# A change to a kernel

A Trainium2 kernel in raw Bass. Each change is traced through the code before it is run; then its result is given, and at the end why.

## The inputs

From the reference program:

~~~python
D_MODEL = 1024
BATCH = 1
SEQ = 2048
DEPTH = 1
A_HEADS = 4
A_DK = 128
A_DV = 128
A_QK = A_HEADS * A_DK
A_WIDTH = A_HEADS * A_DV
CHUNK = 64
B_HEADS = 8
B_KV_HEADS = 2
B_HEAD_DIM = 64
B_GROUP = B_HEADS // B_KV_HEADS
B_WIDTH = B_HEADS * B_HEAD_DIM
B_KV = B_KV_HEADS * B_HEAD_DIM
WINDOW = 128
BLOCK = 128
MIX_WIDTH = A_WIDTH + B_WIDTH
D_FF = -(-8 * D_MODEL // (3 * 256)) * 256
EPS = 1e-6
IN_SIZES = (A_QK, A_QK, A_WIDTH, A_WIDTH, B_WIDTH, B_KV, B_KV)
IN_COLS = sum(IN_SIZES)
SPLITS = tuple(int(s) for s in np.cumsum(IN_SIZES)[:-1])
kernel_name = 'hymba_hgrn2_swa_sink_alibi_block'
_drawn_inputs = setup_inputs
def setup_inputs(seed: int = 0) -> dict:
    key = jax.random.key(seed)
    ks = jax.random.split(key, 13)
    f32 = jnp.float32
    nrm = lambda k, shape, scale: jax.random.normal(k, shape, f32) * scale
    return {
        'x': jax.random.normal(ks[0], (BATCH, SEQ, D_MODEL), f32),
        'ln1_g': 1.0 + nrm(ks[1], (DEPTH, D_MODEL), 0.02),
        'w_in': nrm(ks[2], (DEPTH, D_MODEL, IN_COLS), D_MODEL ** -0.5),
        'lb_logits': nrm(ks[3], (DEPTH + 1, A_QK), 0.1),
        'hgrn_norm_g': 1.0 + nrm(ks[4], (DEPTH, A_WIDTH), 0.02),
        'attn_sinks': nrm(ks[5], (DEPTH, B_HEADS), 0.5),
        'attn_norm_g': 1.0 + nrm(ks[6], (DEPTH, B_WIDTH), 0.02),
        'w_out': nrm(ks[7], (DEPTH, MIX_WIDTH, D_MODEL), MIX_WIDTH ** -0.5),
        'ln2_g': 1.0 + nrm(ks[8], (DEPTH, D_MODEL), 0.02),
        'w_gate': nrm(ks[9], (DEPTH, D_MODEL, D_FF), D_MODEL ** -0.5),
        'w_up': nrm(ks[10], (DEPTH, D_MODEL, D_FF), D_MODEL ** -0.5),
        'w_down': nrm(ks[11], (DEPTH, D_FF, D_MODEL), D_FF ** -0.5),
        'final_g': 1.0 + nrm(ks[12], (D_MODEL,), 0.02),
    }
def setup_inputs(seed=0):
    import zlib
    import numpy as np
    out = dict(_drawn_inputs(seed))
    spreads = {}
    factors = {'lb_logits': 8.0,
     'hgrn_norm_g': 8.0,
     'attn_sinks': 3.336,
     'attn_norm_g': 4.602,
     'ln2_g': 4.975,
     'final_g': 2.888}
    for name, (base, spread) in spreads.items():
        noise = np.random.default_rng([zlib.crc32(name.encode()), seed]).standard_normal(out[name].shape)
        drawn = base * np.exp(spread * noise) if base else spread * noise
        out[name] = __import__('jax').numpy.asarray(drawn.astype(out[name].dtype))
    for name, factor in factors.items():
        out[name] = (out[name] * factor).astype(out[name].dtype)
    return out
~~~

## The kernel

This version passes the check below. Parts that the changes do not touch are left out, as marked.

~~~python
from contextlib import ExitStack
import concourse.bass as bass
from concourse import mybir
F32 = mybir.dt.float32
F32R = mybir.dt.float32r
I32 = mybir.dt.int32
ALU = mybir.AluOpType
ACT = mybir.ActivationFunctionType
AX_X = mybir.AxisListType.X
P = 128
T = 512
TB = T // P
CHUNK = 64
NCH = T // CHUNK
HEADS = 4
KV = 2
PAIRS = 4
BLOCK = 128
EPS = 1e-6
MASKED = -1e30
STEPS = PAIRS * TB
IN_GROUPS = 22
Q_SLOT = (2, 3, 8, 13)
F_SLOT = (4, 9, 14, 18)
# ... lines 25 to 31 stand in the diff
BV_TURN = 2
SWA_SUM, SWA_MUL = 21, 22
# ... lines 34 to 39 stand in the diff
    if slot == 1:
        return 2688
    if slot in Q_SLOT:
        return 2048 + P * Q_SLOT.index(slot)
# ... lines 44 to 46 left out
    for a, first in enumerate(F_SLOT):
# ... lines 48 to 50 left out
def head_at(slot, offset):
    return F_SLOT.index(slot - offset) if slot - offset in F_SLOT else None
def step_at(slot, first):
    return slot - first if 0 <= slot - first < STEPS else None
def is_first(n):
    return isinstance(n, int) and n == 0
def block_program(nc, x, ln1_g, w_in, lb_logits, hgrn_norm_g, attn_sinks, attn_norm_g, w_out, ln2_g,
                  w_gate, w_up, w_down, final_g, out):
    S, D = x.shape[1], x.shape[2]
    FF = w_gate.shape[2]
    NSB = S // T
    KD = D // P
    KF = FF // P
# ... lines 64 to 67 left out
    OUT_B = OUT_A + A_UNITS
    FFN0 = OUT_B + CS - 4
    DOWN0 = FFN0 + 2 * KF
    UNITS = DOWN0 + CS * ND
    assert DOWN_PARTS[1] == 8
    assert UNITS % 2 == 0 and DOWN0 % 2 == 0 and FFN0 % 2 == 0 and (2 * ND) % 2 == 0
    UH = UNITS // 2
# ... lines 75 to 80 left out
    w_out_k = w_out.rearrange("o (k p) n -> (o p) k n", p=P)
# ... lines 82 to 84 left out
    with ExitStack() as ctx:
        def sb(name, shape, dt=F32):
            return ctx.enter_context(nc.sbuf_tensor(name, shape, dt))
        def sem(name):
            return ctx.enter_context(nc.semaphore(name))
        def sems(name, n):
            return [sem(f"{name}{i}") for i in range(n)]
        h = sb("h", [P, KD, T])
        uhi = sb("uhi", [P, KD, T], F32R)
# ... lines 94 to 97 left out
        xs = [sb(f"xs{i}", [P, D]) for i in range(2)]
        os_ = [sb(f"os{i}", [P, D]) for i in range(2)]
# ... lines 100 to 102 left out
        g1row = sb("g1row", [P, D])
# ... lines 104 to 106 left out
        dist0 = sb("dist0", [P, 2 * BLOCK])
        ident = sb("ident", [P, P])
        ones = sb("ones", [P, CHUNK])
        causal = sb("causal", [P, P])
        g2 = sb("g2", [P, KD]); gf = sb("gf", [P, KD])
        ga = sb("ga", [P, HEADS]); gb = sb("gb", [P, PAIRS])
        lbl = sb("lbl", [P, 2, HEADS]); lbs = sb("lbs", [P, 4, HEADS])
# ... lines 114 to 120 stand in the diff
        snrm = sb("snrm", [P, TB]); srnrm = sb("srnrm", [P, TB])
        mx = sb("mx", [P, 2]); nm = sb("nm", [P, 2, 2]); nms = sb("nms", [P, 2])
        es = sb("es", [P, 2]); rs = sb("rs", [P, 2, 2]); den = sb("den", [P, 2]); rd = sb("rd", [P, 2])
        act_at = nc.sbuf_base
        act_at = (act_at + 31) // 32 * 32
        ctx.enter_context(nc.sbuf_tensor("arena", [P, 2 * KF, T], F32))
        ahi = nc.alloc_sbuf_tensor_at("ahi", [P, KF, T], F32R, offset=act_at)
        alo = nc.alloc_sbuf_tensor_at("alo", [P, KF, T], F32R, offset=act_at + KF * T * 4)
        yhi, ylo = ahi, alo
        free_tiles = [act_at + 4 * T * k for k in list(range(KD, KF)) + list(range(KF + KD, 2 * KF))]
        if len(free_tiles) < 28:
            extra = ctx.enter_context(nc.sbuf_tensor("extra", [P, 28 - len(free_tiles), T], F32))
            base = nc.sbuf_base - 4 * T * (28 - len(free_tiles))
# ... lines 134 to 143 left out
        qT = [tile(f"qT{i}") for i in range(PAIRS)]
        pr = [tile(f"pr{i}") for i in range(2)]
        pT = [tile(f"pT{i}") for i in range(2)]
# ... lines 147 to 153 stand in the diff
        factors = os_[1][:, 0:T]
        sacc = os_[0]
        M = [ctx.enter_context(nc.psum_tensor(f"M{i}", [P, T], F32)) for i in range(4)]
# ... lines 157 to 169 stand in the diff
        s_lo = sems("s_lo", 2)
        s_group = sem("s_group")
        s_dpart = sem("s_dpart")
        s_xss = sem("s_xss")
        s_xroot = sem("s_xroot")
        s_xr = sem("s_xr")
        s_xn = sem("s_xn")
        s_ptr0 = sem("s_ptr0")
        s_xh = sems("s_xh", 4)
# ... lines 179 to 185 left out
        s_xuhi = sem("s_xuhi")
# ... lines 187 to 208 left out
        s_oT = sem("s_oT")
# ... lines 210 to 217 left out
        s_yblo = sem("s_yblo")
# ... lines 219 to 250 left out
        s_yalo = sem("s_yalo")
# ... lines 252 to 254 left out
        s_gate = sems("s_gate", 2)
        s_up = sems("s_up", 2)
        s_silu = sems("s_silu", 2)
        s_prod = sems("s_prod", 2)
        s_ahi = sems("s_ahi", 2)
        s_alo = sems("s_alo", 2)
        s_h2 = sems("s_h2", 2)
        s_h2sq = sems("s_h2sq", 2)
        s_h2acc = sems("s_h2acc", 2)
        s_fin = sems("s_fin", 2)
# ... lines 265 to 271 stand in the diff
            if slot == 0:
                eng.wait_ge(s_k, it * 4 + 4)
            elif slot == 1:
                eng.wait_ge(s_bvT, it + 1)
            elif slot in Q_SLOT:
                eng.wait_ge(s_q, it * PAIRS + Q_SLOT.index(slot) + 1)
            else:
                eng.wait_ge((s_tf, s_qs, s_iv, s_gs)[part], it * HEADS + a + 1)
        def wait_unit_used(eng, it, n):
            eng.wait_ge(s_group, it * GROUPS + n - 1)
# ... lines 282 to 288 left out
        def _(sp):
            sp.dma_start(g1row[:, :], ln1_g[0, :].partition_broadcast(P)).then_inc(s_g1, 16)
            def load(it, s, k, src, nb=8, dst=None):
# ... lines 292 to 299 stand in the diff
                if half:
                    sp.wait_ge(s_xtr, it * 2 * TB + b + 1)
                else:
                    sp.wait_ge(s_ptr0, it * 2 * TB + 2 * TB)
                sp.dma_start(xh[b], x_half[bass.ds(it * TB + b, 1), half:half + 1, :, :].rearrange("o h p d -> (o h p) d")
                             ).then_inc(s_xh[b], 16)
            def load_in(it, units):
# ... lines 307 to 313 stand in the diff
                             allow_slow_non_contiguous=True).then_inc(s_par, 16)
            sp.dma_start(gf[:, :], final_g.rearrange("(k p) -> p k", p=P),
                         allow_slow_non_contiguous=True).then_inc(s_par, 16)
            for l in range(2):
                sp.dma_start(lbl[:, l, :], lb_logits[l, :].rearrange("(k p) -> p k", p=P),
                             allow_slow_non_contiguous=True).then_inc(s_par, 16)
            sp.dma_start(sinks[:, :], attn_sinks[0, :].partition_broadcast(P)).then_inc(s_par, 16)
# ... lines 321 to 327 stand in the diff
                    load_in(it, (n,))
# ... lines 329 to 336 stand in the diff
                    load_half(it, 1, c - 4)
                    load(it, n % 2, n // 2, w_out_k[:, :, c * P:(c + 1) * P])
                with sp.Fori(0, KF) as j:
                    load(it, 0, j + FFN0 // 2, w_gate_k[:, :, bass.ds(j * P, P)])
                    load(it, 1, j + FFN0 // 2, w_up_k[:, :, bass.ds(j * P, P)])
# ... lines 342 to 348 stand in the diff
                        load(it, m % 2, cc * ND + DOWN0 // 2 + m // 2,
                             w_down_k[:, k0:k0 + nb, bass.ds(cc * 2 * P + half * P, P)], nb)
                if not final:
                    load_in(it + 1, range(SPLIT + 2))
            over_superblocks(sp, prologue, body)
        @block.tensor
        def _(pe):
            mm, tr = nc.tensor.matmul, nc.tensor.transpose
            def product(bank, s, hi, lo, kb, first, last):
                mm(bank, whi[s][:, kb, :], hi, start=first, stop=False)
                mm(bank, whi[s][:, kb, :], lo, start=False, stop=False)
                return mm(bank, wlo[s][:, kb, :], hi, start=False, stop=last)
            def spread(bank, factors, done):
                for b in range(TB):
                    last = mm(bank[:, b * P:(b + 1) * P], factors[:, b:b + 1].broadcast_to([P, P]), ident[:, :],
                              start=True, stop=True)
                last.then_inc(done, 1)
            def sums(bank, squares, done):
# ... lines 367 to 380 stand in the diff
                    wait_group_read(pe, it, slot - 3)
                elif slot < 2:
                    pe.wait_ge(s_h2[slot], it * (KD // 2) + 1)
                pe.wait_ge(s_lo[slot % 2], it * UH + slot // 2 + 1)
                if slot == 0:
                    pe.wait_ge(s_xulo, it * 2 * TB + 2 * TB)
                for k in range(KD):
# ... lines 388 to 406 stand in the diff
                    pe.wait_ge(s_rroot, it * 2)
                for b in range(TB):
                    last = tr(X[1][:, b * P:(b + 1) * P], ivT[:, b * P:(b + 1) * P], ident[:, :])
                last.then_inc(s_vtr, 1)
            def scores(it, i):
# ... lines 412 to 414 left out
                if b == 0:
                    pe.wait_ge(s_q, it * PAIRS + p + 1)
# ... lines 417 to 431 left out
            def pv(it, i):
# ... lines 433 to 435 left out
                if b == 0 and p:
                    pe.wait_ge(s_oT, it * PAIRS + p)
# ... lines 438 to 444 left out
            def iv_turn(it, a):
# ... lines 446 to 453 left out
            def keys(it, a):
# ... lines 455 to 470 left out
            def update(it, a):
# ... lines 472 to 479 left out
            def output(it, a):
# ... lines 481 to 513 left out
            def final_turn(it, b, banks):
                for s in s_fin:
                    pe.wait_ge(s, it * (KD // 2) + KD // 2)
                for half, bank in enumerate(banks):
                    for c in range(4):
                        last = tr(bank[:, c * P:(c + 1) * P], h[:, 4 * half + c, b * P:(b + 1) * P],
                                  ident[:, :])
                    last.then_inc(s_ftr, 1)
            def slots(it, first, end, former=None):
# ... lines 523 to 538 stand in the diff
                    a = head_at(slot, UPDATE)
                    if a is not None:
                        key_turn(it, a)
                    if slot == BV_TURN:
                        v_values(it)
                    if slot == SWA_SUM:
                        pe.wait_ge(s_oacc, it * (PAIRS - 1) + PAIRS - 1)
                        sums(X[1], qT[0], s_ssum)
                    if slot == SWA_MUL:
                        pe.wait_ge(s_srr, it + 1)
                        spread(X[1], srnrm, s_smul)
                    for begin, step in ((SCORE, scores), (P_TURN, p_turn), (PV, pv)):
# ... lines 551 to 557 stand in the diff
                            step(it, a)
                    if former is not None:
                        if slot == FINAL_SUM:
# ... lines 561 to 569 left out
            def out_b(it):
                for c, bank in zip(range(4, CS), (1, 2, 3, 0)):
                    n = OUT_B + c - 4
                    if bank == 1:
                        pe.wait_ge(s_yb, it * PAIRS + PAIRS)
                    if bank == 0:
                        pe.wait_ge(s_xT, it * 2 * TB + 2 * TB)
                    pe.wait_ge(s_lo[n % 2], it * UH + n // 2 + 1)
                    for k in range(KD):
                        last = product(X[bank][:, :], n % 2, yhi[:, k, :], ylo[:, k, :], k, k == 0, k == KD - 1)
                    last.then_inc(s_group, 1)
            def ffn_group(it, jj, n):
                pe.wait_ge(s_lo[n % 2], it * UH + FFN0 // 2 + 2 * jj + n // 2 + 1)
# ... lines 583 to 586 left out
                last.then_inc(s_group, 1)
            def body(it, final):
# ... lines 589 to 602 left out
                with pe.Fori(0, CS // 2) as cc:
                    for half in range(2):
                        pe.wait_ge(s_h2[half], it * (KD // 2) + cc + 1)
                        for part in range(ND):
                            m = half * ND + part
                            pe.wait_ge(s_lo[m % 2], it * UH + DOWN0 // 2 + cc * ND + m // 2 + 1)
# ... lines 609 to 620 left out
                else:
                    final_turn(it, 0, LAST_BANKS[0])
                    final_sum(it)
                    for b in range(1, TB):
                        if b == TB - 1:
# ... lines 626 to 634 stand in the diff
        def _(act):
            A = nc.scalar.activation
# ... lines 637 to 656 stand in the diff
                        act.wait_ge(s_ktr, it * HEADS + a)
                    A(forget[:, :], bank, ACT.Tanh, scale=0.5).then_inc(s_tf, 1)
                if part == 1:
                    if a:
                        act.wait_ge(s_qdec, it * HEADS + a)
                    A(gateq[:, :], bank, ACT.Tanh, scale=0.5).then_inc(s_tq, 1)
                if part == 2:
                    if a:
                        act.wait_ge(s_ivtr, it * HEADS + a)
                    A(ivT[:, :], bank, ACT.Copy).then_inc(s_iv, 1)
                if part == 3:
                    if a >= 2:
                        act.wait_ge(s_yalo, it * HEADS + a - 1)
                    A(gate[a % 2][:, :], bank, ACT.Tanh, scale=0.5).then_inc(s_tg, 1)
            def iv_turn(it, a):
# ... lines 672 to 674 left out
                A(iv[:, :], X[3][:, :], ACT.Copy).then_inc(s_ivt, 1)
            def key_turn(it, a):
# ... lines 677 to 679 left out
                for c in range(2):
                    r = slice(64 * c, 64 * c + 64)
                    A(kstz[r, :, c, :], X[3][r, :].rearrange("p (b k) -> p b k", b=TB),
                      ACT.Copy).then_inc(s_kz, 1)
            def output(it, a):
# ... lines 685 to 687 left out
                A(sqo[:, :], X[2][:, :], ACT.Square).then_inc(s_sq, 1)
# ... lines 689 to 696 left out
            def scores(it, i):
# ... lines 698 to 701 left out
                for par in range(2):
                    half = pr[w][:, par * 256:(par + 1) * 256]
                    A(half, half, ACT.Exp, scale=0.125, bias=nm[:, w, par:par + 1],
                      accum_out=rs[:, w, par:par + 1])
                A(es[:, :], nms[:, :], ACT.Exp).then_inc(s_exp, 1)
            def p_turn(it, i):
# ... lines 708 to 710 left out
                A(pT[i % 2][:, :], X[1][:, :], ACT.Copy).then_inc(s_pT, 1)
            def pv(it, i):
                if i % TB == TB - 1:
                    p = i // TB
                    act.wait_ge(s_oT, it * PAIRS + p + 1)
                    A(qT[p][:, :], oT[p][:, :], ACT.Square).then_inc(s_osq, 1)
            def x_turn(it, j):
                half, b = divmod(j, TB)
                act.wait_ge(s_xtr, it * 2 * TB + j + 1)
                A(h[:, 4 * half:4 * half + 4, b * P:(b + 1) * P],
                  X[0][:, :].rearrange("p (c t) -> p c t", c=4), ACT.Copy).then_inc(s_xT, 1)
            def final_sum(it):
                act.wait_ge(s_nsum, it * 2 + 2)
                act.wait_ge(s_rroot, it * 2 + 1)
                A(nrm[:, :], X[1][:, 0:TB], ACT.Sqrt, scale=1.0 / D, bias=epst[:, 0:1]).then_inc(s_root, 1)
            def final_turn(it, b, banks):
# ... lines 727 to 729 left out
                A(os_[b % 2][:, 0:D // 2], banks[0][:, :], ACT.Copy, scale=rnrm[:, b:b + 1]).then_inc(s_osa, 1)
            def store(it, b):
                act.wait_ge(s_osa, it * TB + b + 2)
                act.wait_ge(s_osb, it * TB + b + 2)
                act.dma_start(out_t[bass.ds(it * TB + b, 1), :, :].rearrange("o p d -> (o p) d"),
# ... lines 735 to 742 stand in the diff
                    if slot < IN_GROUPS:
                        act.wait_ge(s_group, it * GROUPS + slot + 1)
                    if slot == 1:
                        A(ivT[:, :], bank, ACT.Copy).then_inc(s_bvT, 1)
                    if slot == BV_TURN:
                        act.wait_ge(s_vtr, it + 1)
                        act.wait_ge(s_vcar, it + 1)
                        A(vals[:, 1:TB + 1, :], X[1][:, :].rearrange("p (b k) -> p b k", b=TB),
                          ACT.Copy).then_inc(s_vals, 1)
                    if slot in Q_SLOT:
                        A(qT[Q_SLOT.index(slot)][:, :], bank, ACT.Copy).then_inc(s_q, 1)
# ... lines 754 to 762 left out
                    if slot == SWA_SUM:
                        act.wait_ge(s_ssum, it + 1)
                        A(snrm[:, :], X[1][:, 0:TB], ACT.Sqrt, scale=1.0 / (PAIRS * P),
                          bias=epst[:, 0:1]).then_inc(s_sroot, 1)
                    if slot == SWA_MUL:
                        for p in range(PAIRS):
                            act.wait_ge(s_yb, it * PAIRS + p + 1)
                            A(yhi[:, HEADS + p, :], oT[p][:, :], ACT.Copy).then_inc(s_ybhi, 1)
# ... lines 771 to 809 left out
            def body(it, final):
# ... lines 811 to 815 left out
                A(nrm[:, :], X[0][:, 0:TB], ACT.Sqrt, scale=1.0 / D, bias=epst[:, 0:1]).then_inc(s_root, 1)
# ... lines 817 to 833 left out
                else:
                    with act.Fori(0, CS // 2 - 1) as cc:
                        down_his(it, cc, range(2, 2 * ND + 2))
# ... lines 837 to 839 left out
                        final_turn(it, b, LAST_BANKS[b])
                        store(it, b)
# ... lines 842 to 852 stand in the diff
            over_superblocks(act, prologue, body)
        @block.vector
        def _(dve):
            V = nc.vector
            for s in (*s_h2, s_xn, s_osb):
                dve.sem_inc(s, 1)
            def parameters():
# ... lines 860 to 869 left out
                V.tensor_tensor(lbs[:, 2, :], lbs[:, 0, :], f_mul[:, :], ALU.mult).then_inc(s_ini2, 1)
                dve.wait_ge(s_ini2, 6)
                V.tensor_scalar(f_mul[:, :], lbs[:, 2, :], -0.5, 0.5, ALU.mult, ALU.add).then_inc(s_ini2, 1)
                V.tensor_scalar(f_add[:, :], lbs[:, 2, :], 0.5, 0.5, ALU.mult, ALU.add).then_inc(s_ini2, 1)
                V.tensor_scalar(ga[:, :], ga[:, :], 0.5, None, ALU.mult).then_inc(s_ini2, 1)
                V.tensor_scalar(nsinks[:, :], sinks[:, :], -1.0, None, ALU.mult).then_inc(s_ini2, 1)
                V.tensor_copy(causal[:, :].bitcast(I32), causal[:, :]).then_inc(s_ini2, 1)
                dve.wait_ge(s_ini2, 11)
            def make_lo(it, s, k, nb=8):
# ... lines 879 to 889 stand in the diff
                for half in range(2):
                    n = it * 2 * TB + 2 * b + half + 1
# ... lines 892 to 898 stand in the diff
                w = i % 2
                dve.wait_ge(s_exp, it * STEPS + i + 1)
# ... lines 901 to 905 left out
            def scores(it, i):
# ... lines 907 to 914 left out
                for par in range(2):
                    slope = 2.0 ** -(2 * p + par + 1)
                    half = slice(par * 256, (par + 1) * 256)
                    last = V.scalar_tensor_tensor(out=pr[w][:, half], in0=d[:, :], scalar=8.0 * slope,
# ... lines 919 to 962 left out
            def keys(it, a):
# ... lines 964 to 971 left out
            def update(it, a):
# ... lines 973 to 988 left out
            def output(it, a):
# ... lines 990 to 992 left out
                V.scalar_tensor_tensor(out=gate[a % 2][:, :], in0=X[2][:, :], scalar=ga[:, a:a + 1],
                                       in1=gate[a % 2][:, :], op0=ALU.mult, op1=ALU.mult).then_inc(s_y1, 1)
# ... lines 995 to 1000 left out
            def head_mul(it, a):
# ... lines 1002 to 1004 left out
                V.tensor_tensor(gate[a % 2][:, :], gate[a % 2][:, :], X[3][:, :], ALU.mult).then_inc(s_ya, 1)
            def head_lo(it, a):
                dve.wait_ge(s_yahi, it * HEADS + a + 1)
                V.tensor_tensor(ylo[:, a, :], gate[a % 2][:, :], yhi[:, a, :].bitcast(F32),
                                ALU.subtract).then_inc(s_yalo, 1)
# ... lines 1010 to 1013 left out
            def final_turn(it, b, banks):
# ... lines 1015 to 1017 left out
                V.tensor_scalar(os_[b % 2][:, D // 2:D], banks[1][:, :], rnrm[:, b:b + 1], None,
                                ALU.mult).then_inc(s_osb, 1)
            def slots(it, first, end, former=None):
                for slot in range(first, end):
# ... lines 1022 to 1029 stand in the diff
                    if mul is not None:
                        head_mul(it, mul)
                    bank = M[slot % 3][:, :]
                    if slot == 0:
                        dve.wait_ge(s_group, it * GROUPS + 1)
                        dve.wait_ge(s_kcar, it + 1)
                        for g in range(KV):
                            for par in range(2):
                                V.tensor_copy(keyz[64 * par:64 * par + 64, g, par, BLOCK:BLOCK + T],
                                              M[0][64 * g:64 * g + 64, :]).then_inc(s_k, 1)
# ... lines 1040 to 1042 left out
                    if slot == SWA_MUL:
                        dve.wait_ge(s_smul, it + 1)
                        for p in range(PAIRS):
                            dve.wait_ge(s_osq, it * PAIRS + p + 1)
                            V.scalar_tensor_tensor(out=oT[p][:, :], in0=oT[p][:, :], scalar=gb[:, p:p + 1],
                                                   in1=X[1][:, :], op0=ALU.mult, op1=ALU.mult).then_inc(s_yb, 1)
                        for p in range(PAIRS):
                            dve.wait_ge(s_ybhi, it * PAIRS + p + 1)
                            V.tensor_tensor(ylo[:, HEADS + p, :], oT[p][:, :], yhi[:, HEADS + p, :].bitcast(F32),
                                            ALU.subtract).then_inc(s_yblo, 1)
# ... lines 1053 to 1101 left out
            def read_up(it, jj, j):
                done = it * (KF // 2) + jj + 1
# ... lines 1104 to 1131 left out
            def body(it, final):
# ... lines 1133 to 1163 left out
                else:
                    with dve.Fori(0, CS // 2 - 1) as cc:
                        down_los(it, cc, range(2, 2 * ND + 2))
                    down_los(it, CS // 2 - 1, range(2, 2 * ND))
                    dve.wait_ge(s_dpart, (it + 1) * DPARTS)
                    add_block(it, CS // 2 - 1, 1)
                    final_sum(it)
                    for b in range(TB):
# ... lines 1172 to 1185 stand in the diff
        def _(pool):
# ... lines 1187 to 1208 stand in the diff
            pool.wait_ge(s_dst, 1)
            G.affine_select(out=dist[:, :], in_=dist0[:, :], compare_op=ALU.is_ge, fill=MASKED, base=-1,
                            pattern=[[1, 2 * BLOCK]], channel_multiplier=-1).then_inc(s_dst, 1)
            pool.wait_ge(s_dst, 2)
# ... lines 1213 to 1220 stand in the diff
            def key_steps(it, a):
                n = it * HEADS + a
                pool.wait_ge(s_f, n + 1)
                if a:
                    pool.wait_ge(s_a, n)
                G.tensor_tensor(key[:, :], ones[:, 0:1].broadcast_to([P, T]), forget[:, :],
# ... lines 1227 to 1229 left out
                G.tensor_tensor(key[:, :], key[:, :], cuminv[:, :], ALU.mult).then_inc(s_key, 1)
                pool.wait_ge(s_key, n + 1)
                ends = cum[a % 2][:, :].rearrange("p (c t) -> p c t", c=NCH)[:, :, CHUNK - 1:CHUNK]
                G.tensor_tensor(kstate[:, :].rearrange("p (c t) -> p c t", c=NCH),
                                key[:, :].rearrange("p (c t) -> p c t", c=NCH),
                                ends.broadcast_to([P, NCH, CHUNK]), ALU.mult).then_inc(s_kst, 1)
            def normalise(it, i):
                pool.wait_ge(s_rd, it * STEPS + i + 1)
                halves = pr[i % 2][:, :].rearrange("p (h k) -> p h k", h=2)
                G.tensor_tensor(halves, halves, rd[:, :].rearrange("p (h o) -> p h o", o=1)
                                .broadcast_to([P, 2, 2 * BLOCK]), ALU.mult).then_inc(s_prob, 1)
# ... lines 1241 to 1243 left out
            def carry_state(it, a):
# ... lines 1245 to 1248 left out
            def slots(it, first, end):
                for slot in range(first, end):
                    if slot == 0:
                        if not is_first(it):
                            pool.wait_ge(s_score, it * STEPS)
                        copy(keys_all[:, :, 0:BLOCK], keys_all[:, :, T:T + BLOCK]).then_inc(s_kcar, 1)
                        if not is_first(it):
                            pool.wait_ge(s_pv, it * STEPS)
                        copy(vals[:, 0, :], vals[:, TB, :]).then_inc(s_vcar, 1)
# ... lines 1258 to 1274 stand in the diff
                for c in range(KD):
                    pool.wait_ge(s_hsq, it * KD + c + 1)
                    if c == 0:
                        pool.wait_ge(s_out[0], it * 32 + 16)
                        copy(acc, sqs[0][:, :]).then_inc(s_hacc, 1)
                    else:
                        pool.wait_ge(s_hacc, it * KD + c)
                        G.tensor_tensor(acc, acc, sqs[c % 2][:, :], ALU.add).then_inc(s_hacc, 1)
                for c in range(KD):
# ... lines 1284 to 1287 left out
                    else:
                        pool.wait_ge(s_h2acc[(c - 1) % 2], it * (KD // 2) + (c - 1) // 2 + 2)
                        G.tensor_tensor(acc, acc, sqs[c % 2][:, :], ALU.add).then_inc(s_h2acc[c % 2], 1)
# ... lines 1291 to 1311 left out
~~~

## The check

Each version is built for the chip and then run in the instruction-level simulator with its race detector on. The run must end, and the outputs must be finite and agree with the reference within bounds. A version can fail by a data race, a semaphore race, a deadlock, NaN or inf, wrong values, a read of memory that it has not written, or a refusal by the build. The simulator fills memory that was never written with NaN and refuses most reads of bytes that still belong to an earlier tile.

## Change 1, to the kernel above

~~~diff
--- before.py
+++ after.py
@@ -25,7 +25,8 @@
 SPLIT = 7
 OUT_A = 22
 A_UNITS = 4
-A_KS = ((0, 1), (4, 5), (6, 7), (2, 3))
+A_KS = ((0, 1), (2, 4), (5, 6), (3, 7))
+A_PLAN = {22: (0, 1), 23: (2, 4), 24: (5,), 25: (6,), 26: (7, 3)}
 XT_SLOT = 19
 SLOTS = 27
 SCORE, P_TURN, PV = 3, 4, 5
@@ -34,6 +35,11 @@
 KEY_PRODUCTS, V_TURN, KEYS, UPDATE, OUTPUT, NORM_SUM, NORM_MUL = 2, 3, 3, 4, 5, 6, 7
 PREP_PART = 3
 FINAL_SUM, FINAL_TURN = 0, 2
+def unit_made_at(slot):
+    unit = slot + 2
+    if unit < OUT_A + A_UNITS:
+        return unit
+    return OUT_A + A_UNITS if slot == 25 else None
 def column_of(slot):
     if slot == 0:
         return 2560
@@ -114,7 +120,6 @@
         f_mul = sb("f_mul", [P, HEADS]); f_add = sb("f_add", [P, HEADS])
         sinks = sb("sinks", [P, 8]); nsinks = sb("nsinks", [P, 8])
         epst = sb("epst", [P, 1])
-        zero = sb("zero", [P, 1])
         xss = sb("xss", [P, 1]); xnrm = sb("xnrm", [P, 1]); xrn = sb("xrn", [P, 1])
         nrm = sb("nrm", [P, TB]); rnrm = sb("rnrm", [P, TB])
         hnrm = sb("hnrm", [P, TB]); hrnrm = sb("hrnrm", [P, TB])
@@ -147,7 +152,8 @@
         oT = [tile(f"oT{i}") for i in range(PAIRS)]
         st = [tile(f"st{i}", (P, 4, P)) for i in range(2)]
         xdump = os_[1]
-        first_x = [xs[0], os_[0]] * 2
+        *first_x, first_dump = (nc.alloc_sbuf_tensor_at(f"first{b}", [P, D], F32, offset=act_at + 4 * D * b)
+                                for b in range(TB + 1))
         xh = [xs[q // 2][:, (q % 2) * (D // 2):(q % 2 + 1) * (D // 2)] for q in range(4)]
         upn = xs[1][:, 0:T]
         sqs = gu
@@ -157,13 +163,14 @@
         X = [ctx.enter_context(nc.psum_tensor(f"X{i}", [P, T], F32)) for i in range(4)]
         LAST_BANKS = (X[2:4], M[2:4], M[0:2], X[0:2])
         s_par = sem("s_par")
+        s_idn = sem("s_idn")
         s_ini = sem("s_ini")
         s_ini2 = sem("s_ini2")
         s_ini3 = sem("s_ini3")
         s_dst = sem("s_dst")
         s_g1 = sem("s_g1")
         s_raw = sems("s_raw", 2)
-        s_x0 = sems("s_x0_", 2)
+        s_x0 = sems("s_x0_", TB)
         s_x = sem("s_x")
         s_out = sems("s_out", 2)
         s_hi = sems("s_hi", 2)
@@ -265,7 +272,7 @@
         s_ftr = sem("s_ftr")
         s_osa = sem("s_osa")
         s_osb = sem("s_osb")
-        INI = 14
+        INI, DST = 10, 4
         block = ctx.enter_context(nc.Block())
         def wait_group_read(eng, it, slot):
             a, part = head_part(slot)
@@ -292,8 +299,7 @@
                 if not is_first(it * UH + k):
                     sp.wait_ge(s_lo[s], it * UH + k)
                 sp.dma_start(raw[s][:, 0:nb, :] if dst is None else dst, src).then_inc(s_raw[s], 16)
-            def load_x(it, b, dst, done, buffers):
-                sp.wait_ge(s_xn, it * TB + b + 2 - buffers)
+            def load_x(it, b, dst, done):
                 sp.dma_start(dst[:, :], x_t[bass.ds(it * TB + b, 1), :, :].rearrange("o p d -> (o p) d")
                              ).then_inc(done, 16)
             def load_half(it, half, b):
@@ -307,7 +313,7 @@
                 for n in units:
                     load(it, n % 2, n // 2, w_in_k[:, :, column_of(n):column_of(n) + P])
             for b in range(2):
-                load_x(0, b, first_x[b], s_x0[b], 2)
+                load_x(0, b, first_x[b], s_x0[b])
             load_in(0, (0,))
             for dst, src in ((g2, ln2_g), (ga, hgrn_norm_g), (gb, attn_norm_g)):
                 sp.dma_start(dst[:, :], src.rearrange("o (k p) -> p (o k)", p=P),
@@ -321,7 +327,7 @@
             def prologue():
                 load_in(0, (1,))
                 for b in range(2, TB):
-                    load_x(0, b, first_x[b], s_x0[b % 2], 2)
+                    load_x(0, b, first_x[b], s_x0[b])
                 load_in(0, range(2, SPLIT + 2))
             def body(it, final):
                 for n in range(SPLIT + 2, IN_GROUPS):
@@ -329,8 +335,8 @@
                     if n >= IN_GROUPS - TB:
                         load_half(it, 0, n - (IN_GROUPS - TB))
                 for n in range(OUT_A, OUT_B):
-                    k0 = A_KS[n - OUT_A][0]
-                    load(it, n % 2, n // 2, w_out_k[:, k0:k0 + 2, 0:4 * P],
+                    k0, k1 = A_KS[n - OUT_A]
+                    load(it, n % 2, n // 2, w_out_k[:, k0:k1 + 1:k1 - k0, 0:4 * P],
                          dst=raw[n % 2][:, :, :].rearrange("p (k c) n -> p k (c n)", k=2))
                 for c in range(4, CS):
                     n = OUT_B + c - 4
@@ -342,7 +348,8 @@
                 with sp.Fori(0, CS // 2) as cc:
                     if not final:
                         sp.wait_ge(s_xtr, it * 2 * TB + 2 * TB)
-                        load_x(it + 1, cc, xs[0], s_x, 1)
+                        sp.wait_ge(s_xn, (it + 1) * TB + cc + 1)
+                        load_x(it + 1, cc, xs[0], s_x)
                     for m in range(2 * ND):
                         half, part = divmod(m, ND)
                         k0, nb = 8 * part, DOWN_PARTS[part]
@@ -367,14 +374,14 @@
                 for b in range(TB):
                     last = mm(bank[:, b:b + 1], squares[:, b * P:(b + 1) * P], ones[:, 0:1], start=True, stop=True)
                 last.then_inc(done, 1)
-            def prep(it, b):
+            def prep(it, b, tile=xs[1]):
                 pe.wait_ge(s_xn, it * TB + b + 2)
                 for half in range(2):
                     if not is_first(it * 2 * TB + 2 * b):
                         pe.wait_ge(s_xulo, it * 2 * TB + 2 * b - 1 + half)
                     for c in range(4):
                         k = 4 * half + c
-                        last = tr(X[2 + half][:, c * P:(c + 1) * P], xs[1][:, k * P:(k + 1) * P], ident[:, :])
+                        last = tr(X[2 + half][:, c * P:(c + 1) * P], tile[:, k * P:(k + 1) * P], ident[:, :])
                     last.then_inc(s_ptr0, 1)
             def group(it, slot):
                 if slot >= 3:
@@ -388,19 +395,22 @@
                     last = product(M[slot % 3][:, :], slot % 2, uhi[:, k, :], ulo[:, k, :], k,
                                    k == 0, k == KD - 1)
                 last.then_inc(s_group, 1)
-            def out_a(it, n, kks):
+            def out_a(it, k, first, last_k):
+                n = [k in ks for ks in A_KS].index(True)
                 unit = OUT_A + n
-                for kk in kks:
-                    k = A_KS[n][kk]
-                    if k < HEADS:
-                        pe.wait_ge(s_yalo, it * HEADS + k + 1)
-                    else:
-                        pe.wait_ge(s_yblo, it * PAIRS + k - HEADS + 1)
-                    for c in range(4):
-                        last = product(M[c][:, :], unit % 2, yhi[:, k, :], ylo[:, k, :], 4 * kk + c,
-                                       n == 0 and kk == 0, n == A_UNITS - 1 and kk == 1)
-                if kks[-1] == 1:
-                    last.then_inc(s_group, 1)
+                kk = A_KS[n].index(k)
+                if k < HEADS:
+                    pe.wait_ge(s_yalo, it * HEADS + k + 1)
+                else:
+                    pe.wait_ge(s_yblo, it * PAIRS + k - HEADS + 1)
+                pe.wait_ge(s_lo[unit % 2], it * UH + unit // 2 + 1)
+                for c in (1, 2, 0, 3):
+                    if first and c < 3:
+                        wait_group_read(pe, it, {1: 19, 2: 20, 0: 21}[c])
+                    if first and c == 3:
+                        pe.wait_ge(s_oT, it * PAIRS + PAIRS)
+                    last = product(M[c][:, :], unit % 2, yhi[:, k, :], ylo[:, k, :], 4 * kk + c, first, last_k)
+                return last
             def v_values(it):
                 pe.wait_ge(s_bvT, it + 1)
                 if not is_first(it):
@@ -523,16 +533,10 @@
                 for slot in range(first, end):
                     if slot < IN_GROUPS:
                         group(it, slot)
-                    elif slot == OUT_A:
-                        for s in (19, 20, 21):
-                            wait_group_read(pe, it, s)
-                        pe.wait_ge(s_oT, it * PAIRS + PAIRS)
-                    if OUT_A <= slot < OUT_A + A_UNITS:
-                        unit = slot - OUT_A
-                        pe.wait_ge(s_lo[slot % 2], it * UH + slot // 2 + 1)
-                        out_a(it, unit, (0, 1) if unit < A_UNITS - 1 else (0,))
-                    elif slot == OUT_A + A_UNITS:
-                        out_a(it, A_UNITS - 1, (1,))
+                    for k in A_PLAN.get(slot, ()):
+                        last = out_a(it, k, k == A_PLAN[22][0], k == A_PLAN[26][-1])
+                        if k == A_PLAN[slot][-1] and slot != 24:
+                            last.then_inc(s_group, 1)
                     a = head_at(slot, NORM_MUL)
                     if a is not None:
                         head_mul(it, a)
@@ -551,7 +555,7 @@
                         i = step_at(slot, begin)
                         if i is not None:
                             step(it, i)
-                    for offset, step in ((V_TURN, iv_turn), (KEYS, keys), (UPDATE, update), (OUTPUT, output),
+                    for offset, step in ((KEYS, keys), (V_TURN, iv_turn), (UPDATE, update), (OUTPUT, output),
                                          (NORM_SUM, head_sum)):
                         a = head_at(slot, offset)
                         if a is not None:
@@ -626,9 +630,10 @@
                             pe.wait_ge(s_rroot, it * 2 + 2)
                         final_turn(it, b, LAST_BANKS[b])
             def prologue():
+                pe.wait_ge(s_idn, 3)
+                for b in range(TB):
+                    prep(0, b, first_x[b])
                 pe.wait_ge(s_ini, INI)
-                for b in range(TB):
-                    prep(0, b)
                 slots(0, 0, SPLIT)
             over_superblocks(pe, prologue, body)
         @block.scalar
@@ -637,20 +642,24 @@
             act.sem_inc(s_osa, 1)
             for q in s_out:
                 act.sem_inc(q, 16)
-            act.wait_ge(s_ini, INI)
             def make_hi(it, s, k, nb=8):
                 act.wait_ge(s_raw[s], it * (UH * 16) + k * 16 + 16)
                 A(whi[s][:, 0:nb, :], raw[s][:, 0:nb, :], ACT.Copy).then_inc(s_hi[s], 1)
-            def prep(it, b, src=xs[0]):
+            def prep(it, b, src=xs[0], dump=xdump):
                 if is_first(it):
-                    act.wait_ge(s_x0[b % 2], 16 * (b // 2 + 1))
+                    act.wait_ge(s_x0[b], 16)
                 else:
                     act.wait_ge(s_x, (it - 1) * (TB * 16) + b * 16 + 16)
                 if not is_first(it * TB + b):
                     act.wait_ge(s_xr, it * TB + b)
-                A(xdump[:, :], src[:, :], ACT.Square, accum_out=xss[:, :]).then_inc(s_xss, 1)
+                A(dump[:, :], src[:, :], ACT.Square, accum_out=xss[:, :]).then_inc(s_xss, 1)
                 act.wait_ge(s_xss, it * TB + b + 1)
                 A(xnrm[:, :], xss[:, :], ACT.Sqrt, scale=1.0 / D, bias=epst[:, 0:1]).then_inc(s_xroot, 1)
+            def first_hi(b):
+                for half in range(2):
+                    act.wait_ge(s_ptr0, 2 * b + half + 1)
+                    A(uhi[:, 4 * half:4 * half + 4, b * P:(b + 1) * P],
+                      X[2 + half][:, :].rearrange("p (c t) -> p c t", c=4), ACT.Copy).then_inc(s_xuhi, 1)
             def head_group(it, a, part, bank):
                 if part == 0:
                     if a:
@@ -735,8 +744,8 @@
                               os_[b % 2][:, :]).then_inc(s_out[b % 2], 16)
             def slots(it, first, end, former=None):
                 for slot in range(first, end):
-                    n = slot + 2
-                    if n < OUT_B + 1:
+                    n = unit_made_at(slot)
+                    if n is not None:
                         wait_unit_used(act, it, n)
                         make_hi(it, n % 2, n // 2)
                     bank = M[slot % 3][:, :]
@@ -842,11 +851,15 @@
                     for q in s_out:
                         act.wait_ge(q, NSB * 32 + 16)
             def prologue():
+                act.wait_ge(s_idn, 3)
                 for b in range(TB):
-                    prep(0, b, first_x[b])
-                    if b == 0:
-                        make_hi(0, 0, 0)
-                make_hi(0, 1, 0)
+                    prep(0, b, first_x[b], first_dump)
+                    if b:
+                        first_hi(b - 1)
+                    if b < 2:
+                        make_hi(0, b, 0)
+                first_hi(TB - 1)
+                act.wait_ge(s_ini, INI)
                 act.wait_ge(s_ini2, 3)
                 A(lbs[:, 0:2, :], lbs[:, 2:4, :], ACT.Exp).then_inc(s_ini3, 1)
                 slots(0, 0, SPLIT)
@@ -879,11 +892,13 @@
                 dve.wait_ge(s_hi[s], it * UH + k + 1)
                 V.tensor_tensor(wlo[s][:, 0:nb, :], raw[s][:, 0:nb, :], whi[s][:, 0:nb, :].bitcast(F32),
                                 ALU.subtract).then_inc(s_lo[s], 1)
-            def prep(it, b, src=xs[0]):
+            def prep(it, b, src=xs[0], dst=xs[1]):
                 dve.wait_ge(s_xroot, it * TB + b + 1)
+                if not is_first(it * TB + b):
+                    dve.wait_ge(s_xn, it * TB + b + 1)
                 V.reciprocal(xrn[:, :], xnrm[:, :]).then_inc(s_xr, 1)
                 dve.wait_ge(s_xr, it * TB + b + 1)
-                V.scalar_tensor_tensor(out=xs[1][:, :], in0=src[:, :], scalar=xrn[:, 0:1], in1=g1row[:, :],
+                V.scalar_tensor_tensor(out=dst[:, :], in0=src[:, :], scalar=xrn[:, 0:1], in1=g1row[:, :],
                                        op0=ALU.mult, op1=ALU.mult).then_inc(s_xn, 1)
             def prep_split(it, b):
                 columns = bass.ds(b * P, P)
@@ -892,7 +907,8 @@
                     uh, ul = (u[:, 4 * half:4 * half + 4, columns] for u in (uhi, ulo))
                     xT = X[2 + half][:, :].rearrange("p (c t) -> p c t", c=4)
                     dve.wait_ge(s_ptr0, n)
-                    V.tensor_scalar(uh, xT, 1.0, None, ALU.mult).then_inc(s_xuhi, 1)
+                    if not is_first(it):
+                        V.tensor_scalar(uh, xT, 1.0, None, ALU.mult).then_inc(s_xuhi, 1)
                     dve.wait_ge(s_xuhi, n)
                     V.tensor_tensor(ul, xT, uh.bitcast(F32), ALU.subtract).then_inc(s_xulo, 1)
             def denominators(it, i):
@@ -1022,8 +1038,8 @@
                     i = step_at(slot, P_TURN)
                     if i is not None:
                         denominators(it, i)
-                    n = slot + 2
-                    if n < OUT_B + 1:
+                    n = unit_made_at(slot)
+                    if n is not None:
                         wait_unit_used(dve, it, n)
                         make_lo(it, n % 2, n // 2)
                     mul = head_at(slot, NORM_MUL)
@@ -1172,14 +1188,16 @@
                         final_turn(it, b, LAST_BANKS[b])
             def prologue():
                 for b in range(TB):
-                    prep(0, b, first_x[b])
-                    prep_split(0, b)
-                    if b == 0:
-                        make_lo(0, 0, 0)
-                make_lo(0, 1, 0)
+                    prep(0, b, first_x[b], first_x[b])
+                    if b:
+                        prep_split(0, b - 1)
+                    if b < 2:
+                        make_lo(0, b, 0)
+                prep_split(0, TB - 1)
+                dve.wait_ge(s_ini, INI)
+                dve.wait_ge(s_dst, DST)
                 parameters()
                 slots(0, 0, SPLIT)
-            dve.wait_ge(s_ini, INI)
             dve.wait_ge(s_g1, 16)
             over_superblocks(dve, prologue, body)
         @block.gpsimd
@@ -1187,22 +1205,23 @@
             G = nc.gpsimd
             for s in s_h2acc:
                 pool.sem_inc(s, 1)
-            G.memset(ident[:, :], 0.0).then_inc(s_ini, 1)
+            G.memset(ident[:, :], 0.0).then_inc(s_idn, 1)
+            G.memset(epst[:, :], EPS).then_inc(s_idn, 1)
+            pool.wait_ge(s_idn, 2)
+            G.affine_select(out=ident[:, :], in_=ident[:, :], compare_op=ALU.not_equal, fill=1.0, base=0,
+                            pattern=[[-1, P]], channel_multiplier=1).then_inc(s_idn, 1)
             G.memset(ones[:, :], 1.0).then_inc(s_ini, 1)
-            G.memset(epst[:, :], EPS).then_inc(s_ini, 1)
             G.memset(keyz[:, :, :, :], 0.0).then_inc(s_ini, 1)
             G.memset(vals[:, :, :], 0.0).then_inc(s_ini, 1)
             G.memset(kstz[:, :, :, :], 0.0).then_inc(s_ini, 1)
             G.memset(state[:, :, :], 0.0).then_inc(s_ini, 1)
             G.memset(causal[:, :], -1.0).then_inc(s_ini, 1)
             G.iota(dist[:, :].bitcast(I32), [[1, 2 * BLOCK]], base=-BLOCK, channel_multiplier=-1).then_inc(s_ini, 1)
-            pool.wait_ge(s_ini, 9)
-            G.affine_select(out=ident[:, :], in_=ident[:, :], compare_op=ALU.not_equal, fill=1.0, base=0,
-                            pattern=[[-1, P]], channel_multiplier=1).then_inc(s_ini, 1)
+            pool.wait_ge(s_ini, 7)
             G.affine_select(out=causal[:, :], in_=causal[:, :], compare_op=ALU.is_ge, fill=0.0, base=0,
                             pattern=[[1, P]], channel_multiplier=-1).then_inc(s_ini, 1)
             G.tensor_copy(dist0[:, :], dist[:, :].bitcast(I32)).then_inc(s_ini, 1)
-            pool.wait_ge(s_ini, 12)
+            pool.wait_ge(s_ini, 9)
             G.memset(causal[0:CHUNK, CHUNK:P], 0.0).then_inc(s_ini, 1)
             G.affine_select(out=dist0[:, :], in_=dist0[:, :], compare_op=ALU.is_ge, fill=MASKED, base=BLOCK,
                             pattern=[[-1, 2 * BLOCK]], channel_multiplier=1).then_inc(s_dst, 1)
@@ -1213,8 +1232,7 @@
             G.tensor_copy(dist0[:, BLOCK:2 * BLOCK], dist[:, BLOCK:2 * BLOCK]).then_inc(s_dst, 1)
             G.memset(dist0[:, 0:BLOCK], MASKED).then_inc(s_dst, 1)
             pool.wait_ge(s_dst, 4)
-            pool.wait_ge(s_ini, 13)
-            G.memset(zero[:, :], 0.0).then_inc(s_ini, 1)
+            pool.wait_ge(s_ini, 10)
             def copy(out, in_):
                 return G.tensor_tensor(out, in_, ones[:, 0:1].broadcast_to(list(in_.shape)), ALU.mult)
             keys_all = keyz[:, :, :, :].rearrange("p g r t -> p (g r) t")
@@ -1258,17 +1276,17 @@
                     i = step_at(slot, P_TURN)
                     if i is not None:
                         normalise(it, i)
-                    i = step_at(slot, PV)
+                    for offset, step in ((KEY_PRODUCTS, key_steps), (OUTPUT, carry_state)):
+                        a = head_at(slot, offset)
+                        if a is not None:
+                            step(it, a)
+                    i = step_at(slot, PV + 1)
                     if i is not None and i % TB == TB - 1 and i >= TB:
                         p = i // TB
                         pool.wait_ge(s_osq, it * PAIRS + p + 1)
                         if p >= 2:
                             pool.wait_ge(s_oacc, it * (PAIRS - 1) + p - 1)
                         G.tensor_tensor(qT[0][:, :], qT[0][:, :], qT[p][:, :], ALU.add).then_inc(s_oacc, 1)
-                    for offset, step in ((KEY_PRODUCTS, key_steps), (OUTPUT, carry_state)):
-                        a = head_at(slot, offset)
-                        if a is not None:
-                            step(it, a)
             acc = sacc[:, 0:T]
             def body(it, final):
                 slots(it, SPLIT, SLOTS)
~~~

### Trace

1. The hunks in order.
 - `A_KS` regroups the 8 k-blocks of `w_out`; `A_PLAN` spreads them over slots 22 to 26.
 - `unit_made_at` delays unit 26 from slot 24 to slot 25.
 - The `zero` tile goes.
 - `first_x` becomes four 4 KiB tiles plus `first_dump`, all at `act_at`.
 - `s_idn` is new, `s_x0` has TB members, `INI, DST = 10, 4`.
 - `load_x` loses its wait; the body gets that wait explicitly.
 - The `w_out` load becomes strided.
 - PE: `prep` takes a tile, `out_a` is per k, keys come before iv_turn, the prologue waits `s_idn`.
 - ACT: `first_hi` writes `uhi` for superblock 0.
 - DVE: `prep` in place, an extra `s_xn` wait, `prep_split` one block later.
 - Pool: start-up reordered; the `s_oacc` sum moves to `PV + 1`, after `key_steps`.

2. Weights. `w_out_k[:, k0:k1 + 1:k1 - k0, 0:4 * P]` gives 0:2:1 (0,1), 2:5:2 (2,4), 5:7:1 (5,6), 3:8:4 (3,7). Each is two blocks of 512 columns inside KD = 8. The destination view puts block kk, column group c at index 4*kk+c, which is what `4 * kk + c` reads with `kk = A_KS[n].index(k)`. All k from 0 to 7 occur once in `A_PLAN`: 0,1,2,4,5,6,7,3. The innermost run stays contiguous.

3. Accumulation. `first` is true only for k=0, on each of M1, M2, M0, M3; `last_k` only for k=3. `first` reaches only the first matmul of each bank's chain, so the bits are cleared once per bank. Is a bank still read when cleared? Slots 19, 20, 21 wrote M1, M2, M0 (slot%3), and the map `{1: 19, 2: 20, 0: 21}` waits for just those. M3 waits `s_oT` at PAIRS, as the removed block did. Closed.

4. Group counts and unit reuse. Entering slot 22, `s_group` is 22 (it = 0). Slot 22 makes it 23 (k=1), slot 23 makes it 24 (k=4), slot 24 skips, slot 25 makes it 25 (k=6), slot 26 makes it 26 (k=3). Four increments, as before. Unit 24 holds (5,6) and shares buffer 0 with unit 26. Making unit 26 waits for 25, met only after k=6. Unit 25 waits for 24, after k=4 has ended unit 23. No weight is overwritten early. `unit_made_at(24)` is None and slot 25 gives 26, so no unit is missed.

5. Can that delay make a cycle? DVE slot 23 starts with `make_lo` of unit 25, needing PE k=2 and k=4. k=4 needs `s_yblo` 1, issued in DVE slot 22 under SWA_MUL, which needs PE's slot 22 `spread`, after units that are already made. k=2 needs `s_yalo` 3: head 2's `head_mul` is at slot 14+7=21. Its `head_lo` call is left out. If it sat at offset 9, DVE would wait on itself; but head 3 would then fall at slot 27, past SLOTS, so inside this loop an offset is at most 8, slot 22. DVE slot 25 waits for PE k=6, at the top of PE slot 25, needing `s_yblo` 3 and unit 24, both earlier. k=3 stays at slot 26, where the old program also waited for head 3. No cycle in the printed lines.

6. First tiles. KF = 2816/128 = 22, so `ahi` is 22 tiles of 2048 bytes. `first_x[0..3]` covers 16384 bytes, tiles 0 to 7, which are `yhi`. `first_dump` covers tiles 8 and 9, which are `free_tiles`, handed to transient tensors. Could a transient write race with the dump? The last Square increments `s_xss`; ACT waits for it before Sqrt, whose `s_xroot` leads to `s_xn`, `s_ptr0`, `s_xuhi`, `s_xulo` and then group 0's `s_xulo` wait of 8. Writes of slot work to the transient tiles hang from a group or later. The Pool memset targets keyz, vals, kstz and state carry values between superblocks, so they cannot live in an arena that the FFN overwrites; causal, ident and ones are `sb` tensors. `yhi` writes likewise follow the transposes. Closed.

7. In-place `prep`. SP fills `first_x[b]` under its own `s_x0[b]`, 16 each. ACT reads it, then Sqrt, then `s_xroot`; DVE waits b+1 and only then overwrites. PE waits `s_xn >= b + 2` (one pre-increment). `xrn` is overwritten at b=1 after `s_xn >= 2`, which is the previous reader's completion. `xnrm` is protected by ACT's `s_xr >= b`. Closed.

8. Banks X2 and X3. For b=1 PE waits `s_xulo` 1 then 2. DVE's subtraction waits `s_xuhi` n, and ACT increments that after its own read. So PE's rewrite follows both readers, and ACT and DVE never read the same bank together; ACT moves on to the other bank. The PSUM page says two reading engines also collide in a bank, so that ordering matters, and the `s_xuhi` wait supplies it. `s_xuhi` gets its first 8 increments from ACT, all waited for by DVE, and from 9 on its increments are DVE's own: `if not is_first(it)`. No ambiguous wait.

9. Prologue progress. ACT order: prep 0, hi 0, prep 1, first_hi 0, hi 1, prep 2, first_hi 1, prep 3, first_hi 2, first_hi 3. DVE: prep 0, lo 0, prep 1, split 0, lo 1, prep 2, split 1, and so on. ACT prep 1 needs `s_xr` 1, from DVE prep 0. first_hi 1 needs `s_ptr0` 4, hence `s_xulo` 2 from split 0, which needs only first_hi 0. SP's loads of units 0 and 1 and of all x blocks need no `s_lo`. ACT's later `s_ini2 >= 3` wait comes after first_hi 3, which is what DVE's last split needs before `parameters()`. It runs through.

10. Start-up counts. `s_idn`: ident, epst, then affine_select = 3. `s_ini`: ones, keyz, vals, kstz, state, causal, iota = 7; causal select and dist0 copy = 9; causal memset = 10 = INI. `s_dst`: dist0 select 1, dist select 2, copy and memset 4 = DST. The old 14 also had ident twice, epst and zero, which accounts for the four lost. The distance tables are read by DVE's `scores` in the printed lines, and DVE waits DST. ident and epst are read after `s_idn` 3. `zero` appears in no printed line after its memset; left-out lines cannot be examined.

11. Pool move. The last sum has i=15, slot 21; PE's SWA_SUM at slot 21 waits `s_oacc` 3. Pool needs `s_osq` 4 from ACT slot 20, so no cycle. p=2 still waits `s_oacc` 1. carry_state and key_steps do not touch qT in the printed lines.

12. Swapped `keys` and `iv_turn` on PE, both at offset 3. ACT's `iv_turn` reads X[3]; the bank and waits of PE `keys` are left out. Its Pool inputs come from slot F+2, before any ACT iv_turn of F+3. Nothing printed shows a dependence of `keys` on iv_turn, but this is the unseen residue.

13. Body. The explicit `s_xn >= (it + 1) * TB + cc + 1` equals the old formula with one buffer. DVE's new wait at superblock 1, b=0 is 5 = 1+4 increments, already met. xs[0] and xs[1] are unused by the prologue, and `load_half(it, 0, ...)` still waits all `s_ptr0`.

14. Weighing: no certain fault was found. The riskiest new access is `first_dump` over transient tiles 8 and 9, closed by `act.wait_ge(s_xss, it * TB + b + 1)` feeding `s_xroot`. The remaining doubt is the left-out waits of `keys` and `head_lo`. The forecast is that the version passes.

Verdict before the run: it passes the check (chance of passing: 82 in 100).

### Result

The version passed the check.

## Why change 1 passed

A near version failed with a data race:

~~~text
RaceCondition: Single-core race (core 0)
WRITE(xrn) without proper synchronization with prior op READ(xrn) which is DVE instruction #2, but this WRITE is only synchronized with DVE instructions through #1.
Prior Instruction I-5785 : DVE TensorScalarPtr wait:S[s_xr]>=1 out=[dt.float32@first0_79_set:[[1024, 128], [1, 1024]]] in=[dt.float32@first0_79_set:[[1024, 128], [1, 1024]], dt.float32@xrn_set:[[1, 128], [1, 1]], dt.float32@g1row_set:[[1024, 128], [1, 1024]]] op0=AluOpType.mult reverse0=False op1=AluOpType.mult reverse1=False apply_transpose=False is_tensor_scalar_addr=False is_scalar_tensor_tensor=True is_tensor_tensor_scan=False negate_second_output=False  update:S[s_xn]++1
[cut]
~~~

From that version to this one:

~~~diff
--- before.py
+++ after.py
@@ -895,4 +895,6 @@
             def prep(it, b, src=xs[0], dst=xs[1]):
                 dve.wait_ge(s_xroot, it * TB + b + 1)
+                if not is_first(it * TB + b):
+                    dve.wait_ge(s_xn, it * TB + b + 1)
                 V.reciprocal(xrn[:, :], xnrm[:, :]).then_inc(s_xr, 1)
                 dve.wait_ge(s_xr, it * TB + b + 1)
~~~

The place that broke in the near version was `xrn`, one `[P, 1]` tile rewritten for every block. In the kernel before the change, `prep_split(0, b)` stood between two calls of `prep`. Its `dve.wait_ge(s_ptr0, n)` follows PE's transposes, and those follow `pe.wait_ge(s_xn, it * TB + b + 2)`, so the scaling instruction of block b had completed before the next reciprocal.

Change 1 puts `prep(0, 1, ...)` before `prep_split(0, 0)`. Between `prep(0, 0, ...)` and `prep(0, 1, ...)` now stands only `make_lo(0, 0, 0)`, whose printed wait is on `s_hi`. The remaining path is `s_xroot >= 2`: ACT's `prep` for b=1 waits `s_xr >= 1`, which the first reciprocal raises, not the reader of `xrn`.

The near version's message says this: the write is synchronized only through DVE #1, while I-5785, DVE #2, reads `xrn` and updates `s_xn`. The part of the message shown does not name the writer, but the only printed instruction that writes `xrn` is `V.reciprocal`, the next one after the b=0 reader is at b=1, and the repair puts its wait before it.

The added `dve.wait_ge(s_xn, it * TB + b + 1)` waits for 2 at b=1: one pre-increment and I-5785's completion. The deciding rule, that a later DVE write must be synchronized with DVE instructions through the earlier reader of the same bytes (here all of `xrn`), comes from the message. The Vector engine page of the Trainium skill measures same-engine read-after-write, not this write after a read; the chip's behaviour here is not run.

The trace in hindsight. The forecast was right. Step 7 decided it: it closes the reuse of `xrn` with `s_xn >= 2` at b=1, the wait that the near version lacks. Step 14 ranked `first_dump` as riskiest instead, with the `s_xss` wait as its guard; that guard holds in the code.

Step 5 (`head_lo` placement), step 6 (which transients occupy tiles 8 and 9), step 10 (any further reader of `zero`) and step 12 (waits of PE `keys`) rested partly on left-out lines. The pass settles these for the simulator only.

To carry over. When a software-pipelining change moves a consumer stage behind the next producer, check each single-buffered scratch tile for a wait on its last reader's completion, since the moved stage may have supplied that wait.
